# A change to a kernel

A Trainium2 kernel in raw Bass. Each change is traced through the code before it is run; then its result is given, and at the end why.

## The inputs

From the reference program:

~~~python
D_MODEL = 1024
BATCH = 1
SEQ = 512
DEPTH = 2
CHUNK = 64
Q_BLOCK = 128
EPS = 1e-6
ROPE_THETA = 10000.0
CONV_DIM = D_MODEL
CONV_W = 3
SSD_HEADS = 16
SSD_HEAD_DIM = 64
SSD_DIM = SSD_HEADS * SSD_HEAD_DIM
SSD_GROUPS = 2
SSD_STATE = 64
SSD_CONV_W = 4
SSD_CONV_DIM = SSD_DIM + 2 * SSD_GROUPS * SSD_STATE
IN_EVEN = 3 * CONV_DIM + SSD_DIM + SSD_CONV_DIM + SSD_HEADS
MIX_EVEN = CONV_DIM + SSD_DIM
DIFF_HEADS = 8
DIFF_HEAD_DIM = 64
D_FF = 2816
N_EXPERTS = 8
TOP_K = 2
MOE_BLOCK = 128
N_EVEN = (DEPTH + 1) // 2
N_ODD = DEPTH // 2
kernel_name = "hybrid_conv_ssd_diffattn_moe_trunk"
~~~

The reference program's inputs, by name, type and shape:

~~~text
x: float32 [1, 512, 1024]
even_norm_mix: float32 [1, 1024]
even_w_in: float32 [1, 1024, 5392]
even_conv_w: float32 [1, 3, 1024]
ssd_conv_w: float32 [1, 4, 1280]
ssd_conv_b: float32 [1, 1280]
ssd_dt_bias: float32 [1, 16]
ssd_a_log: float32 [1, 16]
ssd_d: float32 [1, 16]
ssd_norm_g: float32 [1, 1024]
even_w_out: float32 [1, 2048, 1024]
even_norm_ffn: float32 [1, 1024]
ffn_w_gate: float32 [1, 1024, 2816]
ffn_w_up: float32 [1, 1024, 2816]
ffn_w_down: float32 [1, 2816, 1024]
odd_norm_mix: float32 [1, 1024]
attn_w_qkv: float32 [1, 1024, 3072]
attn_q_norm: float32 [1, 64]
attn_k_norm: float32 [1, 64]
attn_lambda_q1: float32 [1, 64]
attn_lambda_k1: float32 [1, 64]
attn_lambda_q2: float32 [1, 64]
attn_lambda_k2: float32 [1, 64]
attn_sub_norm: float32 [1, 128]
attn_w_o: float32 [1, 1024, 1024]
odd_norm_ffn: float32 [1, 1024]
moe_w_router: float32 [1, 1024, 8]
moe_w_gate: float32 [1, 8, 1024, 2816]
moe_w_up: float32 [1, 8, 1024, 2816]
moe_w_down: float32 [1, 8, 2816, 1024]
~~~

## The kernel

This version passes the check below. Parts that the changes do not touch are left out, as marked.

~~~python
import math
import numpy as np
import concourse.bass as bass
from concourse import mybir
F32 = mybir.dt.float32
F32R = mybir.dt.float32r
BF16 = mybir.dt.bfloat16
I32 = mybir.dt.int32
U32 = mybir.dt.uint32
ALU = mybir.AluOpType
ACT = mybir.ActivationFunctionType
AX = mybir.AxisListType
P = 128
D = 1024
SEQ = 512
NT = SEQ // P
KD = D // P
EPS = 1e-6
LINE = 1024
INFO = 8
ROW = D + INFO
# ... lines 22 to 32 left out
FF = 2816
FT = FF // P
HALF_FT = FT // 2
HALF_UNITS = (HALF_FT + 1) // 2
E = 8
# ... lines 38 to 46 stand in the diff
WSLOTS = 4
S_CHUNKS = 6
S_RAW = 6
S_HL = 6
S_AHEAD = 5
S_UNITS = 3 * (FT // 4 * 4 + FT % 4)
# ... lines 53 to 75 left out
def build_trunk(nc, t, h_slots):
    base = (nc.sbuf_base + LINE - 1) // LINE * LINE
    top = nc.sbuf_usable_end
    def place(name, shape, dtype, offset):
        n = int(np.prod(shape[1:])) * 4
        assert base + offset + n <= top, (name, base + offset + n - top)
        return nc.alloc_sbuf_tensor_at(name, shape, dtype, offset=base + offset), offset + n
# ... lines 83 to 92 left out
    ident, o = place("ident", [P, P], F32, o)
# ... lines 94 to 149 left out
    h_tok, _ = place("h_tok", [P, NT, ROW], F32, 5 * NT * D * 4 - NT * INFO * 4)
    hT, _ = place("hT", [P, KD, SEQ], F32, 3 * NT * D * 4)
    sq_dump, _ = place("sq_dump", [P, D], F32, scratch)
    ps = nc.alloc_psum_tensor("ps", [P, 8, 512], F32)
# ... lines 154 to 219 left out
    for half in range(2):
# ... lines 221 to 241 left out
    top_i, o = place("top_i", [P, NT, 8], U32, o)
    pass_t, o = place("pass_t", [P, 2, 16], I32, o)
# ... lines 244 to 335 left out
        def token_out(g, u0, depth, source, between=None):
# ... lines 337 to 653 left out
        def turn_y(i, tile):
            if i in (2, 3) and tile in (1, 3):
                turn(1, 2 * i - 4 + tile // 2, lambda tt: zs[:, tt, :])
            if (i, tile) == (4, 0):
                turned_parts(1, NT - 1)
# ... lines 659 to 668 left out
        for half in range(2):
# ... lines 670 to 703 left out
        for half in range(2):
# ... lines 705 to 836 left out
        def turned_high(n, hi, u0, scale=1.0, last_two=None):
# ... lines 838 to 881 left out
        for tt in range(NT):
# ... lines 883 to 952 left out
        for half in range(2):
# ... lines 954 to 1071 left out
        def keep_hT(tt, halves=(0, 1)):
# ... lines 1073 to 1158 left out
        for half in range(2):
# ... lines 1160 to 1186 left out
    def _(dve):
        def turned_low(n, tt, hi, lo, scale=1.0):
# ... lines 1189 to 1245 left out
        for tt in range(NT):
# ... lines 1247 to 1309 left out
        half = slice(64, P)
# ... lines 1311 to 1414 left out
        for c in range(NT):
            for g in range(2):
                z = zs[:, c, 512 * g:512 * g + 512]
                ins = dve.scalar_tensor_tensor(z, z, stat[:, 48 + 2 * c + g:49 + 2 * c + g],
# ... lines 1419 to 1425 left out
        for half in range(2):
# ... lines 1427 to 1572 left out
        for tt in (0, 1):
# ... lines 1574 to 1600 left out
def build_experts(nc, out, h_slots, acc_evac, soft_end, x_sb, sem, place, ps, gain, gain_in, ident, ones, t_incl, stat,
                  w_slots, gate_in, up_in, down_in, rt, idx, top_i, pass_t, load_expert_round,
                  block, h_tok, h_made, norm_h, moe_ss, scratch, t_moe):
    CAP2 = CAP - P
    o = 4 * NT * D * 4
    xT, o = place("xT", [P, KD, CAP], F32, o)
    xT_next, o = place("xT_next", [P, KD, CAP], F32, o)
# ... lines 1608 to 1610 left out
    sum_rows2, o = place("sum_rows2", [P, D], F32, o)
# ... lines 1612 to 1617 left out
    y_rows, o = place("y_rows_sb", [P, D], F32, o)
    y_rows2, o = place("y_rows2_sb", [P, D], F32, o)
    assert o <= 8 * NT * D * 4
    first_info, o2 = place("first_info", [P, 2, INFO], F32, soft_end)
    pass_info, o2 = place("pass_info", [P, 4, 2], F32, o2)
    rest_info, o2 = place("rest_info", [P, 4, 2], F32, o2)
    out_rows = out[0]
    last_rows, _ = place("last_rows", [P, D], F32, scratch + 65536 - D * 4)
    last_sums, _ = place("last_sums", [P, D], F32, 5 * NT * D * 4 + 2 * D * 4)
# ... lines 1627 to 1641 stand in the diff
    s_x0_lo, _ = place("s_x0_lo", [P, KD, P], F32R, o_s)
    s_x_hi, s_x_lo = (s_x0_hi, s_x1_hi), (s_x0_lo, s_x1_lo)
# ... lines 1644 to 1648 left out
    more, end, first_more = cut(232, 8), cut(240, 8), cut(248, 8)
    slot_f, gate, iota_e, iota_w, ones8 = cut(256, 8), cut(264, 8), cut(272, 8), cut(280, 16), cut(296, 8)
    key, sorted_key = cut(304, 8), cut(312, 8)
    work, gdiff = cut(320, 64), cut(384, 12)
    pass_e, pos = cut(400, 8), cut(416, 8)
    width_e, base_e, delta_e, over = cut(424, 8), cut(432, 8), cut(440, 8), cut(600, 32)
    steps, first_e, back_no = cut(448, 128), cut(88, 8), cut(632, 8)
# ... lines 1656 to 1661 left out
    rows_got, pool_step = sem("rows_got"), sem("pool_step")
    x_turned, x_copied, xT_made = sem("x_turned"), sem("x_copied"), sem("xT_made")
    tile_done, silu_done, hid_made = sem("tile_done"), sem("silu_done"), sem("hid_made")
    down_done, acc_read = sem("down_done"), sem("acc_read")
    y_turned, y_copied = sem("y_turned"), sem("y_copied")
    first_in, info_got = sem("first_in"), sem("info_got")
    out_begun, sums_got, sums_made, sums_stored = sem("out_begun"), sem("sums_got"), sem("sums_made"), sem("sums_stored")
    places_ready, pick_made, picked = sem("places_ready"), sem("pick_made"), sem("picked")
    xT_started = sem("xT_started")
    s_in = [sem(f"s_in{i}") for i in range(S_RAW)]
    s_high, s_low, s_used = sem("s_high"), sem("s_low"), sem("s_used")
    s_x_high, s_x_low = sem("s_x_high"), sem("s_x_low")
    s_silu_done, s_hid_made, s_hid_turned = sem("s_silu_done"), sem("s_hid_made"), sem("s_hid_turned")
# ... lines 1675 to 1685 stand in the diff
        return (ROUNDS - s + WSLOTS - 1) // WSLOTS
    def chunk_units(r):
        return 4 if r < S_CHUNKS - 1 else FT % 4
    def gate_unit(t, r):
        return t * S_UNITS + sum(2 * chunk_units(q) + (chunk_units(q - 1) if q else 0) for q in range(r))
    def up_unit(t, r):
# ... lines 1692 to 1697 stand in the diff
        eng.wait_ge(s_high, u + 1)
        return eng.tensor_tensor(s_lo[u % S_HL][:], s_raw[u // 2 % S_RAW][:, u % 2, :], s_hi[u % S_HL][:].bitcast(F32),
# ... lines 1700 to 1703 left out
    def _(sp):
        def load_rows(w):
            sp.dma_start(x_rows[:], h_slots[bass.ds(w * CAP, P), :]).then_inc(rows_got, 16)
            sp.dma_start(x_rows2[0:CAP2, :], h_slots[bass.ds(w * CAP + P, CAP2), :]).then_inc(rows_got, 16)
        def load_small_rows(w):
            sp.dma_start(x_rows[:], h_slots[w * CAP:w * CAP + P, :]).then_inc(rows_got, 16)
        def load_small(t):
            w = WIDE + t
            e = sp.value_load(pass_t[0:1, 0, w:w + 1], min_val=0, max_val=E - 1)
            w_gate, w_up, w_down = t_moe
            def load(u, src, n):
# ... lines 1715 to 1721 stand in the diff
            for r in range(S_CHUNKS):
                c = slice(512 * r, min(512 * r + 512, FT * P))
                for u0, weight in ((gate_unit(t, r), w_gate), (up_unit(t, r), w_up)):
                    if r < S_CHUNKS - 1:
# ... lines 1726 to 1729 left out
                for q in ((r - 1,) if 1 <= r < S_CHUNKS - 1 else (r - 1, r) if r else ()):
                    for i in range(0, chunk_units(q), 2):
# ... lines 1732 to 1738 stand in the diff
        for w in range(WIDE):
            e = sp.value_load(pass_t[0:1, 0, w:w + 1], min_val=0, max_val=E - 1)
            for r in range(ROUNDS):
# ... lines 1742 to 1745 left out
                if r == WSLOTS:
                    if w == 0:
                        sp.wait_ge(scattered, 16 * 2 * NT)
                        sp.dma_start(first_info[:, 0, :], h_slots[0:P, D:ROW]).then_inc(first_in, 16)
                        sp.dma_start(first_info[0:CAP2, 1, :], h_slots[P:CAP, D:ROW]).then_inc(first_in, 16)
# ... lines 1751 to 1760 stand in the diff
                    sp.dma_start(out_rows[r * P:(r + 1) * P, :], x_sb[:, r, :]).then_inc(out_begun, 16)
        for t in range(SMALL):
            load_small(t)
        sp.wait_ge(extras_made, 1)
        n = n_extra(sp)
# ... lines 1766 to 1772 stand in the diff
                for r in range(ROUNDS):
                    sp.wait_ge(down_done, x * ROUNDS + (WIDE * ROUNDS + max(0, r - WSLOTS + 1)))
                    load_expert_round(sp, e, r, r % WSLOTS)
        sp.wait_ge(sums_stored, n * 32 + rows_through(E))
        sp.sem_inc(pool_step, 1)
    @block.tensor
    def _(pe):
# ... lines 1780 to 1786 left out
        for u in range(1, NT):
            mm = pe.matmul(ps[:, 7, 8 * u:32], ones[:], sel[:, 0:32 - 8 * u], start=False, stop=(u == NT - 1),
                           skip_group_check=True)
        mm.then_inc(ranked, 1)
        keep_clock(3, 0)
        pe.wait_ge(h_made, NT)
# ... lines 1793 to 1800 stand in the diff
        pe.sem_inc(x_turned, 2)
        def turn_x_main():
            for k in range(KD):
                mm = pe.transpose(ps[:, 6 + k // 4, (k % 4) * P:(k % 4 + 1) * P], x_rows[:, k * P:(k + 1) * P],
                                  ident[:])
            mm.then_inc(x_turned, 1)
        def turn_x_rest(bank=6):
# ... lines 1808 to 1810 left out
            mm.then_inc(x_turned, 1)
        def turn_y(lo, n, bank=6):
            for k in range(KD):
                mm = pe.transpose(ps[0:n, bank + k // 4, (k % 4) * P:(k % 4 + 1) * P], yT[:, k, lo:lo + n], ident[:])
            mm.then_inc(y_turned, 1)
        def hidden_tile(f, bank, s, width, first=False):
# ... lines 1817 to 1831 left out
        def main_pass(w, width):
            def hidden(f):
                u, g = w * ROUNDS + f // 2, w * FT + f
                s = u % WSLOTS
                if f % 2 == 0:
                    pe.wait_ge(gate_in[s], 16 * (u // WSLOTS + 1))
                    pe.wait_ge(up_in[s], 16 * (u // WSLOTS + 1))
                if g >= 3:
                    pe.wait_ge(hid_made, g - 2)
                hidden_tile(f, 3 + g % 3, s, width, g == 0)
            def down_round(r):
                u = w * ROUNDS + r
                pe.wait_ge(hid_made, w * FT + 2 * r + 2)
                pe.wait_ge(down_in[u % WSLOTS], 16 * (u // WSLOTS + 1))
                down(r, u % WSLOTS, width)
            if w:
                pe.wait_ge(xT_made, w + 1)
# ... lines 1849 to 1856 stand in the diff
                    pe.wait_ge(acc_read, w)
                    pe.wait_ge(x_copied, w * 2 + 2)
                    turn_y(0, P)
# ... lines 1860 to 1871 stand in the diff
            down_round(ROUNDS - 1)
        def small_pass(t):
            xh, xl = s_x_hi[t % 2], s_x_lo[t % 2]
            def products(out, sh, sl, u, cut, first, last):
                wh, wl = s_hi[u % S_HL][:, cut], s_lo[u % S_HL][:, cut]
# ... lines 1877 to 1883 stand in the diff
                    wait_low(pe, u0 + i)
                    for j in range(per):
# ... lines 1886 to 1905 stand in the diff
                pe.wait_ge(s_hid_low, g + 1)
                u0 = down_unit(t, r)
                for i in range(chunk_units(r)):
                    wait_low(pe, u0 + i)
                    c = slice(i * P, (i + 1) * P)
# ... lines 1911 to 1941 stand in the diff
                    if t >= 1:
# ... lines 1943 to 1957 stand in the diff
            for r in range(ROUNDS):
# ... lines 1959 to 1962 left out
                for f in (2 * r, 2 * r + 1):
                    if f >= 3:
                        pe.wait_ge(hid_made, x * FT + (WIDE * FT + f - 2))
                    hidden_tile(f, 3 + f % 3, s, CAP)
                pe.wait_ge(hid_made, x * FT + (WIDE * FT + 2 * r + 2))
                pe.wait_ge(down_in[s], there)
                down(r, s, CAP)
            pe.wait_ge(acc_read, x + (WIDE + 1))
# ... lines 1971 to 1978 left out
    def _(act):
# ... lines 1980 to 1982 left out
        for b in range(2):
            act.wait_ge(picked, b + 1)
            act.activation(xT[:, 3 * b:3 * b + 3, :], ps[:, b, 0:3 * CAP].rearrange("p (a b) -> p a b", a=3),
                           ACT.Copy).then_inc(xT_started, 1)
        def gate_act(f, bank):
            act.activation(silu_g[:, f % 2, :], ps[:, bank, 0:CAP], ACT.Silu).then_inc(silu_done, 1)
        def copy_y(dst, rows, gates, bank=6):
            for h in range(2):
# ... lines 1991 to 2009 stand in the diff
        made = [0]
        def high_parts(upto):
            while made[0] <= min(upto, SMALL * S_UNITS - 1):
                u = made[0]
                q = u // 2
                act.wait_ge(s_in[q % S_RAW], 16 * (q // S_RAW + 1))
                if u in (0, 3):
                    act.wait_ge(down_done, WIDE * ROUNDS - 1 + u // 3)
                if u >= S_HL:
                    act.wait_ge(s_used, u - S_HL + 1)
                act.activation(s_hi[u % S_HL][:], s_raw[q % S_RAW][:, u % 2, :], ACT.Copy).then_inc(s_high, 1)
                made[0] += 1
        def small_pass(t):
            def hidden_high(r):
# ... lines 2024 to 2030 stand in the diff
                high_parts(up_unit(t, r) - 1 + S_AHEAD)
                if r == 0 and t >= 1:
                    small_y_copy(t - 1, y_rows)
                if r >= 1:
                    hidden_high(r - 1)
# ... lines 2036 to 2054 stand in the diff
            act.wait_ge(info_got, infos_through(w + 1))
            if w < E - 1:
                act.wait_ge(sums_made, sums_through(w))
            for h in range(2):
                act.activation(dst[:, 512 * h:512 * h + 512], ps[:, h, :], ACT.Copy,
                               scale=pass_info[:, w % 3, 1:2]).then_inc(s_y_copied, 1)
        for w in range(WIDE):
            for f in range(FT):
# ... lines 2063 to 2066 left out
                gate_act(f, 3 + g % 3)
                if f == 4 and w >= 1:
# ... lines 2069 to 2075 stand in the diff
        small_y_copy(SMALL - 1, last_rows)
        act.wait_ge(extras_made, 1)
        n = n_extra(act)
        with act.Fori(0, EXTRA) as x:
            with act.If(x < n):
                for f in range(FT):
                    act.wait_ge(tile_done, x * FT + (WIDE * FT + f + 1))
                    act.wait_ge(hid_made, x * FT + (WIDE * FT + f - 1))
                    gate_act(f, 3 + f % 3)
                act.wait_ge(y_turned, x * 2 + (2 * WIDE + 1))
                act.wait_ge(info_got, x * 2 + (infos_through(E) + 2))
                act.wait_ge(sums_made, x * 2 + sums_through(E))
# ... lines 2088 to 2091 left out
    def _(pool):
# ... lines 2093 to 2096 left out
        for j in range(2 * NT):
            pool.indirect_dma_start(h_slots, bass.IndirectOffsetOnAxis(ap=slot_i[:, j:j + 1], axis=0),
                                    h_tok[:, j % NT, :], None).then_inc(scattered, 16)
# ... lines 2100 to 2107 left out
        def add(sums, got, n):
            pool.tensor_tensor(sums[0:n, :], sums[0:n, :], got[0:n, :], ALU.add).then_inc(sums_made, 1)
        pool.wait_ge(out_begun, 16 * NT)
        for w in range(E - 1):
            pool.wait_ge(info_got, infos_through(w + 1))
# ... lines 2113 to 2119 stand in the diff
                pool.wait_ge(y_copied, 2 * w + 1)
                add(sum_rows, y_rows, P)
                pool.wait_ge(y_copied, 2 * w + 2)
                add(sum_rows2, y_rows2, CAP2)
                pool.wait_ge(sums_made, 2 * w + 2)
# ... lines 2125 to 2133 stand in the diff
        with pool.Fori(0, EXTRA) as x:
            with pool.If(x < n):
                pool.wait_ge(info_got, x * 2 + (infos_through(E) + 2))
                pool.wait_ge(sums_stored, x * 32 + rows_through(E - 1))
                pool.sem_inc(pool_step, 1)
# ... lines 2139 to 2145 stand in the diff
                pool.sem_inc(pool_step, 1)
                send(sum_rows, pass_info, 3, P)
                send(sum_rows2, rest_info, 3, CAP2)
        pool.wait_ge(sums_stored, n * 32 + rows_through(E - 1))
# ... lines 2150 to 2155 left out
    def _(dve):
# ... lines 2157 to 2173 left out
        dve.scalar_tensor_tensor(key, cnt, float(E), back_no, ALU.mult, ALU.add)
        dve.tensor_tensor(work[:, 0:32], rank, sel, ALU.mult)
# ... lines 2176 to 2185 stand in the diff
        dve.drain()
        dve.reduce_sum(mine, w3, AX.X)
        dve.wait_ge(places_ready, 1)
        dve.drain()
        for tt in range(NT):
            ins = dve.tensor_scalar(pick[:, tt, :], place_no[:], mine[:, tt:tt + 1], None, ALU.is_equal)
        ins.then_inc(pick_made, 1)
        dve.tensor_tensor(work.rearrange("p (e j) -> p e j", e=8), key.unsqueeze(1).to_broadcast([P, 8, 8]),
                          key.unsqueeze(2).to_broadcast([P, 8, 8]), ALU.is_gt)
# ... lines 2195 to 2211 stand in the diff
        dve.tensor_tensor_scan(end, ones8, more, 0.0, ALU.mult, ALU.add)
        dve.drain()
# ... lines 2214 to 2219 stand in the diff
        dve.tensor_tensor(delta_e, delta_e, width_e, ALU.subtract)
        dve.drain()
        dve.tensor_tensor(delta_e, delta_e, base_e, ALU.subtract)
# ... lines 2223 to 2226 left out
        dve.sem_inc(x_copied, 2)
# ... lines 2228 to 2287 left out
        def main_info(w):
            if w >= 3:
                dve.wait_ge(sums_stored, rows_through(w - 2))
            read_info(pass_info, w % 3, x_rows[:, D:ROW], P, w * CAP)
# ... lines 2292 to 2296 left out
        def copy_x_main(dst):
            for h in range(2):
                ins = dve.tensor_copy(dst[:, 4 * h:4 * h + 4, 0:P],
                                      ps[:, 6 + h, :].rearrange("p (a b) -> p a b", a=4))
            ins.then_inc(x_copied, 1)
        def copy_x_rest(dst, bank=6):
            return dve.tensor_copy(dst[:, :, P:CAP], ps[:, bank, 0:KD * CAP2].rearrange("p (a b) -> p a b", a=KD))
        def copy_acc():
# ... lines 2305 to 2307 left out
            dve.drain().then_inc(acc_read, 1)
        def small_x_low(t):
            for h in range(2):
                dve.wait_ge(s_x_high, 2 * t + h + 1)
                dve.tensor_tensor(s_x_lo[t % 2][:, 4 * h:4 * h + 4, :], ps[:, 6 + h, :].rearrange("p (a b) -> p a b", a=4),
                                  s_x_hi[t % 2][:, 4 * h:4 * h + 4, :].bitcast(F32), ALU.subtract).then_inc(s_x_low, 1)
# ... lines 2314 to 2319 left out
        def small_pass(t):
            def hidden_low(r):
# ... lines 2322 to 2328 stand in the diff
                n = 512 if r < S_CHUNKS - 1 else 256
                if t == 0 and r == 0:
# ... lines 2331 to 2336 left out
                low_parts(up_unit(t, r) + chunk_units(r) - 1 + S_AHEAD)
                dve.wait_ge(s_used, up_unit(t, r) + chunk_units(r))
# ... lines 2339 to 2347 stand in the diff
                    low_parts(down_unit(t, r - 1) + S_AHEAD)
# ... lines 2349 to 2354 stand in the diff
                dve.wait_ge(s_y_copied, 2 * (SMALL - 1) + h + 1)
                c = slice(512 * h, 512 * h + 512)
                dve.tensor_tensor(last_sums[:, c], last_rows[:, c], last_sums[:, c], ALU.add).then_inc(last_made, 1)
        for w in range(WIDE):
            for f in range(FT):
# ... lines 2360 to 2366 stand in the diff
                        dve.wait_ge(first_in, 32)
# ... lines 2368 to 2379 stand in the diff
                dve.tensor_copy(xT[:], xT_next[:]).then_inc(xT_made, 1)
                dve.wait_ge(down_done, (w + 1) * ROUNDS)
                copy_acc()
        for t in range(SMALL):
            small_pass(t)
# ... lines 2385 to 2393 stand in the diff
                read_info(pass_info, 3, x_rows[:, D:ROW], P, extra_no)
                dve.tensor_scalar(extra_no, extra_no, -float(P), None, ALU.add)
                dve.drain()
                read_info(rest_info, 3, x_rows2[:, D:ROW], CAP2, extra_no)
                dve.tensor_scalar(extra_no, extra_no, -float(CAP2), None, ALU.add)
                dve.drain()
                for f in range(FT):
                    dve.wait_ge(silu_done, x * FT + (WIDE * FT + f + 1))
# ... lines 2402 to 2440 left out
~~~

## The check

Each version is built for the chip and then run in the instruction-level simulator with its race detector on. The run must end, and the outputs must be finite and agree with the reference within bounds. A version can fail by a data race, a semaphore race, a deadlock, NaN or inf, wrong values, a read of memory that it has not written, or a refusal by the build. The simulator fills memory that was never written with NaN and refuses most reads of bytes that still belong to an earlier tile.

## Change 1, to the kernel above

~~~diff
--- before.py
+++ after.py
@@ -38,9 +38,10 @@
 GROUP = 32
 CAP = 160
 FREE = 132
-SMALL = 3
+SMALL = 4
 WIDE = E - SMALL
-WIDTHS = (CAP,) + (FREE,) * (WIDE - 1) + (P,) * SMALL
+RESTS = WIDE + 1
+RANK_WIDTHS = (CAP,) + (FREE,) * WIDE + (P,) * (SMALL - 1)
 EXTRA = 7
 MAXPASS = E + EXTRA
 ROUNDS = FT // 2
@@ -1627,15 +1628,19 @@
     place_no, o3 = place("place_no", [P, CAP], F32, scratch + 49152)
     pick, _ = place("pick", [P, NT, CAP], F32, o3)
     w_home = (scratch, scratch + 24576, NT * D * 4 + 24576, NT * D * 4)
-    s_raw = [place(f"s_raw{i}", [P, 2, 1024], F32, w_home[(3, 0)[i // 3]] + 8192 * (i % 3))[0] for i in range(S_RAW)]
-    s_hi = [place(f"s_hi{i}", [P, 1024], F32R, w_home[1 + i // 3] + 8192 * (i % 3))[0] for i in range(S_HL)]
-    s_lo = [place(f"s_lo{i}", [P, 1024], F32R, w_home[1 + i // 3] + 8192 * (i % 3) + 4096)[0] for i in range(S_HL)]
+    s_raw = [place(f"s_raw{i}", [P, 2, 1024], F32, w_home[i // 3] + 8192 * (i % 3))[0] for i in range(S_RAW)]
+    s_hi = [place(f"s_hi{i}", [P, 1024], F32R, w_home[2 + i // 3] + 8192 * (i % 3))[0] for i in range(S_HL)]
+    s_lo = [place(f"s_lo{i}", [P, 1024], F32R, w_home[2 + i // 3] + 8192 * (i % 3) + 4096)[0] for i in range(S_HL)]
     s_silu, o_s = place("s_silu", [P, 2, 512], F32, 4 * NT * D * 4)
     s_hid, o_s = place("s_hid", [P, 2, 512], F32, o_s)
+    xT_rest, o_s = place("xT_rest", [P, KD, CAP2], F32, o_s)
     assert o_s <= 4 * NT * D * 4 + 2 * KD * CAP * 4
     s_hid_hi, o_s = place("s_hid_hi", [P, 2, 512], F32R, o_hid)
     s_hid_lo, o_s = place("s_hid_lo", [P, 2, 512], F32R, o_s)
     s_x1_hi, o_s = place("s_x1_hi", [P, KD, P], F32R, o_s)
+    rest_silu, o_s = place("rest_silu", [P, 2, P], F32, o_s)
+    rest_hid, o_s = place("rest_hid", [P, P], F32, o_s)
+    rest_hidT, o_s = place("rest_hidT", [P, 2, P], F32, o_s)
     assert o_s <= o_hid + (FT + 2) * CAP * 4
     s_x1_lo, _ = place("s_x1_lo", [P, KD, P], F32R, scratch + 65536 - D * 4)
     s_x0_hi, o_s = place("s_x0_hi", [P, KD, P], F32R, 8 * NT * D * 4)
@@ -1675,11 +1680,13 @@
     s_hid_high, s_hid_low = sem("s_hid_high"), sem("s_hid_low")
     s_y_copied, last_got, last_made = sem("s_y_copied"), sem("last_got"), sem("last_made")
     def rows_through(w):
-        return 32 * min(w, WIDE) + 16 * max(0, w - WIDE)
+        return 32 * min(w, RESTS) + 16 * max(0, w - RESTS)
     def infos_through(w):
-        return 2 * min(w, WIDE) + max(0, w - WIDE)
+        return 2 * min(w, RESTS) + max(0, w - RESTS)
     def sums_through(w):
-        return 2 * min(w, WIDE) + max(0, min(w, E - 1) - WIDE)
+        return 2 * min(w, RESTS) + max(0, min(w, E - 1) - RESTS)
+    def small_x_turned(t):
+        return 2 * WIDE + 1 + t + min(t, 1)
     def main_uses(s):
         return (WIDE * ROUNDS - s + WSLOTS - 1) // WSLOTS
     def extra_uses(s):
@@ -1692,6 +1699,12 @@
         return gate_unit(t, r) + chunk_units(r)
     def down_unit(t, r):
         return up_unit(t, r + 1) + chunk_units(r + 1) if r + 1 < S_CHUNKS else (t + 1) * S_UNITS - chunk_units(r)
+    def chunk_banks(t, r):
+        return (4, 5) if t == 0 or r % 2 == 0 else (2, 3)
+    def turned_bank(t, r):
+        return 6 if t == 0 else 6 + r % 2
+    def same_banks(t, r):
+        return (t == 0 and r > 0) or (t == 1 and r == 0)
     def wait_low(eng, u):
         eng.wait_ge(s_low, u + 1)
     def low_part(eng, u):
@@ -1715,7 +1728,9 @@
                 q = u // 2
                 if q in (0, 3):
                     sp.wait_ge(down_done, WIDE * ROUNDS - 3 + q // 3)
-                if q >= S_RAW:
+                if q >= S_RAW and 2 * (q - S_RAW) < S_UNITS:
+                    sp.wait_ge(s_used, 2 * (q - S_RAW) + 2)
+                elif q >= S_RAW:
                     wait_low(sp, 2 * (q - S_RAW) + 1)
                 sp.dma_start(s_raw[q % S_RAW][:].rearrange("p a (b n) -> p (a b) n", n=n),
                              src.rearrange("(k p) n -> p k n", p=P)).then_inc(s_in[q % S_RAW], 16)
@@ -1732,7 +1747,7 @@
                         b = 4 * q + i
                         load(down_unit(t, q) + i, w_down[e, b * P:(b + 2) * P, :], D)
                 if r == 0 and t + 1 < SMALL:
-                    sp.wait_ge(x_turned, 2 * WIDE + t + 1)
+                    sp.wait_ge(x_turned, small_x_turned(t))
                     sp.wait_ge(info_got, infos_through(w + 1))
                     load_small_rows(w + 1)
         sp.wait_ge(order_made, 1)
@@ -1751,10 +1766,7 @@
                     else:
                         sp.wait_ge(info_got, infos_through(w + 1))
                     sp.wait_ge(x_turned, w * 2 + 2)
-                    if w + 1 < WIDE:
-                        load_rows(w + 1)
-                    else:
-                        load_small_rows(w + 1)
+                    load_rows(w + 1)
                 if w == 1 and r < NT:
                     if r == 0:
                         sp.wait_ge(acc_evac, 48)
@@ -1766,7 +1778,7 @@
         with sp.Fori(0, EXTRA) as x:
             with sp.If(x < n):
                 e = sp.value_load(pass_t[0:1, 0, bass.ds(x + E, 1)], min_val=0, max_val=E - 1)
-                sp.wait_ge(x_turned, x * 2 + (2 * WIDE + SMALL))
+                sp.wait_ge(x_turned, x * 2 + (2 * RESTS + SMALL - 1))
                 sp.wait_ge(info_got, x * 2 + infos_through(E))
                 load_rows(x + E)
                 sp.wait_ge(s_used, SMALL * S_UNITS)
@@ -1793,8 +1805,8 @@
         pe.wait_ge(pick_made, 1)
         for k in range(KD):
             for tt in range(NT):
-                mm = pe.matmul(ps[:, k // 3, (k % 3) * CAP:(k % 3 + 1) * CAP], h_tok[:, tt, k * P:(k + 1) * P],
-                               pick[:, tt, :], start=(k % 3 == 0 and tt == 0), stop=(tt == NT - 1),
+                mm = pe.matmul(ps[:, k // 3, (k % 3) * CAP:(k % 3) * CAP + FREE], h_tok[:, tt, k * P:(k + 1) * P],
+                               pick[:, tt, 0:FREE], start=(k % 3 == 0 and tt == 0), stop=(tt == NT - 1),
                                skip_group_check=True)
             if k % 3 == 2 or k == KD - 1:
                 mm.then_inc(picked, 1)
@@ -1849,8 +1861,11 @@
             else:
                 pe.wait_ge(xT_started, 2)
             for r in range(ROUNDS):
-                if r == 7 and w + 1 < WIDE:
-                    pe.wait_ge(x_copied, w * 2 + 3)
+                if r == 8:
+                    if w + 1 < WIDE:
+                        pe.wait_ge(x_copied, w * 2 + 3)
+                    else:
+                        pe.wait_ge(s_x_low, 2)
                 hidden(2 * r)
                 hidden(2 * r + 1)
                 if r == 1 and w >= 1:
@@ -1860,12 +1875,12 @@
                 if r == 2 and w >= 1:
                     pe.wait_ge(y_copied, w * 2 - 1)
                     turn_y(P, CAP2)
-                if r == 5:
+                if r == 6:
                     if w >= 1:
                         pe.wait_ge(y_copied, w * 2)
-                    pe.wait_ge(rows_got, w * 32 + (32 if w + 1 < WIDE else 16))
+                    pe.wait_ge(rows_got, 32 * (w + 1))
                     turn_x_main()
-                if r == 7 and w + 1 < WIDE:
+                if r == 8:
                     turn_x_rest()
                 if r >= 1:
                     down_round(r - 1)
@@ -1877,7 +1892,26 @@
                 pe.matmul(out, sh, wh, start=first, stop=False, skip_group_check=True)
                 pe.matmul(out, sh, wl, start=False, stop=False, skip_group_check=True)
                 return pe.matmul(out, sl, wh, start=False, stop=last, skip_group_check=True)
-            def hidden_cols(u0, r, bank, then=None):
+            def rest_hidden(u, r, i, half):
+                n = 512 if r < S_CHUNKS - 1 else 256
+                for a in range(2):
+                    for j in range(1024 // n):
+                        k = 1024 // n * (i - 1 + a) + j
+                        for c in range(n // P):
+                            mm = pe.matmul(ps[GROUP * c:GROUP * c + GROUP, (3, 7)[half], 0:P], xT_rest[:, k, :],
+                                           s_raw[u // 2 % S_RAW][:, a, n * j + P * c:n * j + P * c + P],
+                                           start=(k == 0), stop=(k == KD - 1), skip_group_check=True)
+                return mm
+            def rest_down(u, r, i):
+                for a in range(2):
+                    f = i - 1 + a
+                    for c in range(4):
+                        mm = pe.matmul(ps[GROUP * c:GROUP * c + GROUP, 2, 0:256],
+                                       rest_hidT[:, r % 2, GROUP * f:GROUP * f + GROUP],
+                                       s_raw[u // 2 % S_RAW][:, a, 256 * c:256 * c + 256],
+                                       start=(r == 0 and f == 0), stop=(4 * r + f == FT - 1), skip_group_check=True)
+                return mm
+            def hidden_cols(u0, r, bank, half, then=None):
                 n = 512 if r < S_CHUNKS - 1 else 256
                 per = 1024 // n
                 for i in range(chunk_units(r)):
@@ -1886,20 +1920,23 @@
                         k = per * i + j
                         mm = products(ps[:, bank, 0:n], xh[:, k, :], xl[:, k, :], u0 + i, slice(n * j, n * j + n),
                                       k == 0, k == KD - 1)
+                    if t == 0 and i % 2 == 1:
+                        mm = rest_hidden(u0 + i, r, i, half)
                     mm.then_inc(s_used, 1)
-                    if then and i == min(2, chunk_units(r) - 1):
+                    if then and i == (chunk_units(r) - 1 if t == 0 else min(2, chunk_units(r) - 1)):
                         then()
             def turn_hidden(r):
                 g = t * S_CHUNKS + r
                 pe.wait_ge(s_hid_made, g + 1)
                 if g >= 2:
                     pe.wait_ge(s_hid_low, g - 1)
-                if t == 0 and r < 2:
-                    pe.wait_ge(y_copied, 2 * WIDE - 1 + r)
                 if r == 2 or r == 3:
                     pe.wait_ge(s_x_low, 2 * min(t + 2, SMALL))
+                if t == 0:
+                    m = GROUP * chunk_units(r)
+                    pe.transpose(ps[:, 3, 2 * P:2 * P + m], rest_hid[0:m, :], ident[0:m, 0:m])
                 for b in range(chunk_units(r)):
-                    mm = pe.transpose(ps[:, 6 + r % 2, b * P:(b + 1) * P], s_hid[:, r % 2, b * P:(b + 1) * P], ident[:])
+                    mm = pe.transpose(ps[:, turned_bank(t, r), b * P:(b + 1) * P], s_hid[:, r % 2, b * P:(b + 1) * P], ident[:])
                 mm.then_inc(s_hid_turned, 1)
             def down_rows(r, then=None):
                 g = t * S_CHUNKS + r
@@ -1911,31 +1948,38 @@
                     for h in range(2):
                         mm = products(ps[:, h, :], s_hid_hi[:, r % 2, c], s_hid_lo[:, r % 2, c], u0 + i,
                                       slice(512 * h, 512 * h + 512), r == 0 and i == 0, 4 * r + i == FT - 1)
+                    if t == 0 and i % 2 == 1:
+                        mm = rest_down(u0 + i, r, i)
                     mm.then_inc(s_used, 1)
                     if then and i == 1:
                         then()
             pe.wait_ge(s_x_low, 2 * t + 2)
+            if t == 0:
+                pe.wait_ge(x_copied, 2 * WIDE + 1)
             for r in range(S_CHUNKS):
                 g = t * S_CHUNKS + r
-                gate_bank, up_bank = (4, 5) if r % 2 == 0 else (2, 3)
-                if g >= 2:
+                gate_bank, up_bank = chunk_banks(t, r)
+                if same_banks(t, r):
+                    pe.wait_ge(s_silu_done, g)
+                    pe.wait_ge(s_hid_made, g)
+                elif g >= 2:
                     pe.wait_ge(s_silu_done, g - 1)
+                if t == 1 and r == 1:
+                    pe.wait_ge(y_copied, 2 * WIDE + 1)
+                hidden_cols(gate_unit(t, r), r, gate_bank, 0, (lambda: turn_hidden(r - 1)) if r else None)
                 if t == 0 and r == 1:
-                    pe.wait_ge(acc_read, WIDE)
-                hidden_cols(gate_unit(t, r), r, gate_bank, (lambda: turn_hidden(r - 1)) if r else None)
+                    pe.wait_ge(y_copied, 2 * WIDE - 1)
+                    turn_y(P, CAP2, 0)
                 if g >= 2:
                     pe.wait_ge(s_hid_made, g - 1)
-                hidden_cols(up_unit(t, r), r, up_bank)
+                hidden_cols(up_unit(t, r), r, up_bank, 1)
                 if t == 0 and r == 0:
                     pe.wait_ge(acc_read, WIDE)
-                    pe.wait_ge(s_x_low, 2)
-                    turn_y(0, P)
+                    turn_y(0, P, 0)
                 if t == 0 and r == 1:
-                    pe.wait_ge(y_copied, 2 * WIDE - 1)
-                    pe.wait_ge(s_hid_low, 1)
-                    turn_y(P, CAP2)
-                if r == 2 and t + 1 < SMALL:
-                    pe.wait_ge(rows_got, 32 * (WIDE - 1) + 16 * (t + 2))
+                    pe.wait_ge(y_copied, 2 * WIDE)
+                if r == 2 and 0 < t < SMALL - 1:
+                    pe.wait_ge(rows_got, 32 * WIDE + 16 * (t + 1))
                     pe.wait_ge(s_hid_low, g)
                     turn_x_main()
                 if r == 1:
@@ -1943,15 +1987,19 @@
                         pe.wait_ge(s_y_copied, 2 * t)
                 if r >= 1:
                     down_rows(r - 1, (lambda: turn_hidden(r)) if r == S_CHUNKS - 1 else None)
+                if t == 0 and r == 2:
+                    pe.wait_ge(rows_got, 32 * WIDE + 16)
+                    pe.wait_ge(s_hid_made, 3)
+                    turn_x_main()
             down_rows(S_CHUNKS - 1)
         for w in range(WIDE):
-            main_pass(w, WIDTHS[w])
+            main_pass(w, FREE)
         for t in range(SMALL):
             small_pass(t)
         def extra_pass(x):
             pe.wait_ge(s_y_copied, 2 * SMALL)
-            pe.wait_ge(rows_got, x * 32 + (32 * WIDE + 16 * SMALL))
-            pe.wait_ge(y_copied, x * 2 + 2 * WIDE)
+            pe.wait_ge(rows_got, x * 32 + (32 * RESTS + 16 * (SMALL - 1)))
+            pe.wait_ge(y_copied, x * 2 + 2 * RESTS)
             turn_x_main()
             turn_x_rest(3)
             pe.wait_ge(xT_made, x + (WIDE + 1))
@@ -1991,19 +2039,19 @@
                 ins = act.activation(dst[0:rows, 512 * h:512 * h + 512], ps[0:rows, bank + h, :], ACT.Copy,
                                      scale=gates[0:rows, :])
             ins.then_inc(y_copied, 1)
-        def copy_wide_main(w):
+        def copy_wide_main(w, bank=6):
             act.wait_ge(y_turned, 2 * w + 1)
             act.wait_ge(info_got, infos_through(w + 1))
             if w >= 1:
                 act.wait_ge(sums_made, 2 * w - 1)
-            copy_y(y_rows, P, pass_info[:, w % 3, 1:2])
-        def copy_wide_rest(w):
+            copy_y(y_rows, P, pass_info[:, w % 3, 1:2], bank)
+        def copy_wide_rest(w, bank=6):
             act.wait_ge(y_turned, 2 * w + 2)
             if w >= 1:
                 act.wait_ge(sums_made, 2 * w)
-            copy_y(y_rows2, CAP2, rest_info[:, w % 3, 1:2])
+            copy_y(y_rows2, CAP2, rest_info[:, w % 3, 1:2], bank)
         def small_x_high(t):
-            act.wait_ge(x_turned, 2 * WIDE + t + 1)
+            act.wait_ge(x_turned, small_x_turned(t))
             for h in range(2):
                 act.activation(s_x_hi[t % 2][:, 4 * h:4 * h + 4, :], ps[:, 6 + h, :].rearrange("p (a b) -> p a b", a=4),
                                ACT.Copy).then_inc(s_x_high, 1)
@@ -2024,7 +2072,10 @@
                 g = t * S_CHUNKS + r
                 n = chunk_units(r) * P
                 act.wait_ge(s_hid_turned, g + 1)
-                act.activation(s_hid_hi[:, r % 2, 0:n], ps[:, 6 + r % 2, 0:n], ACT.Copy).then_inc(s_hid_high, 1)
+                if t == 0:
+                    m = GROUP * chunk_units(r)
+                    act.activation(rest_hidT[:, r % 2, 0:m], ps[:, 3, 2 * P:2 * P + m], ACT.Copy)
+                act.activation(s_hid_hi[:, r % 2, 0:n], ps[:, turned_bank(t, r), 0:n], ACT.Copy).then_inc(s_hid_high, 1)
             for r in range(S_CHUNKS):
                 g = t * S_CHUNKS + r
                 n = 512 if r < S_CHUNKS - 1 else 256
@@ -2036,19 +2087,36 @@
                 act.wait_ge(s_used, up_unit(t, r))
                 if g >= 2:
                     act.wait_ge(s_hid_made, g - 1)
-                act.activation(s_silu[:, r % 2, 0:n], ps[:, (4, 2)[r % 2], 0:n], ACT.Silu).then_inc(s_silu_done, 1)
+                if t == 0:
+                    m = GROUP * chunk_units(r)
+                    act.activation(rest_silu[0:m, r % 2, :], ps[0:m, 3, 0:P], ACT.Silu)
+                act.activation(s_silu[:, r % 2, 0:n], ps[:, chunk_banks(t, r)[0], 0:n], ACT.Silu).then_inc(s_silu_done, 1)
+                if t == 0 and r == 1:
+                    copy_wide_rest(WIDE - 1, 0)
+                if t == 1 and r == 0:
+                    rest_y_copy()
                 high_parts(up_unit(t, r) + chunk_units(r) - 1 + S_AHEAD)
                 if t == 0 and r == 0:
-                    copy_wide_main(WIDE - 1)
-                if t == 0 and r == 1:
-                    copy_wide_rest(WIDE - 1)
-                if r == 2 and t + 1 < SMALL:
+                    copy_wide_main(WIDE - 1, 0)
+                if r == 2 and 0 < t < SMALL - 1:
                     small_x_high(t + 1)
                 if r == S_CHUNKS - 1:
                     high_parts(down_unit(t, r - 1) + S_AHEAD)
                     hidden_high(r)
                 if r >= 1:
                     high_parts(down_unit(t, r - 1) + chunk_units(r - 1) - 1 + S_AHEAD)
+                if t == 0 and r == 2:
+                    small_x_high(1)
+        def rest_y_copy():
+            act.wait_ge(info_got, infos_through(RESTS))
+            act.wait_ge(sums_made, 2 * WIDE)
+            for c in range(4):
+                ins = act.activation(y_rows2[0:GROUP, 256 * c:256 * c + 256], ps[GROUP * c:GROUP * c + GROUP, 2, 0:256],
+                                     ACT.Copy)
+            ins.then_inc(y_copied, 1)
+            act.wait_ge(y_copied, 2 * WIDE + 1)
+            act.activation(y_rows2[0:CAP2, :], y_rows2[0:CAP2, :], ACT.Copy, scale=rest_info[0:CAP2, WIDE % 3, 1:2]
+                           ).then_inc(y_copied, 1)
         def small_y_copy(t, dst):
             w = WIDE + t
             act.wait_ge(s_used, (t + 1) * S_UNITS)
@@ -2069,7 +2137,7 @@
                     copy_wide_main(w - 1)
                 if f == 6 and w >= 1:
                     copy_wide_rest(w - 1)
-                if f == 12 and w + 1 == WIDE:
+                if f == 14 and w + 1 == WIDE:
                     small_x_high(0)
         for t in range(SMALL):
             small_pass(t)
@@ -2113,7 +2181,7 @@
             if w:
                 pool.wait_ge(sums_stored, rows_through(w))
             fetch(sum_rows, pass_info, w % 3, P)
-            if w < WIDE:
+            if w < RESTS:
                 fetch(sum_rows2, rest_info, w % 3, CAP2)
             pool.wait_ge(sums_got, rows_through(w + 1))
             if w < WIDE:
@@ -2125,9 +2193,12 @@
             else:
                 pool.wait_ge(s_y_copied, 2 * (w - WIDE + 1))
                 add(sum_rows, y_rows, P)
+                if w < RESTS:
+                    pool.wait_ge(y_copied, 2 * RESTS)
+                    add(sum_rows2, y_rows2, CAP2)
                 pool.wait_ge(sums_made, sums_through(w + 1))
             send(sum_rows, pass_info, w % 3, P)
-            if w < WIDE:
+            if w < RESTS:
                 send(sum_rows2, rest_info, w % 3, CAP2)
         pool.wait_ge(extras_made, 1)
         n = n_extra(pool)
@@ -2139,7 +2210,7 @@
                 fetch(sum_rows, pass_info, 3, P)
                 fetch(sum_rows2, rest_info, 3, CAP2)
                 pool.wait_ge(sums_got, x * 32 + (rows_through(E - 1) + 32))
-                pool.wait_ge(y_copied, x * 2 + (2 * WIDE + 2))
+                pool.wait_ge(y_copied, x * 2 + (2 * RESTS + 2))
                 add(sum_rows, y_rows, P)
                 add(sum_rows2, y_rows2, CAP2)
                 pool.wait_ge(sums_made, x * 2 + (sums_through(E) + 2))
@@ -2176,10 +2247,12 @@
         dve.drain()
         dve.max(sorted_key, key)
         dve.drain()
-        dve.tensor_scalar(first_e, key, sorted_key[:, 0:1], None, ALU.is_equal)
+        dve.tensor_scalar(first_e, key, sorted_key[:, 1:2], None, ALU.is_equal)
         dve.max_index(top_i[:, 0, :], sorted_key, key)
         dve.drain()
-        dve.tensor_copy(pass_t[:, 0, 0:E], top_i[:, 0, :])
+        dve.tensor_copy(pass_t[:, 0, 0:WIDE], top_i[:, 0, 1:WIDE + 1])
+        dve.tensor_copy(pass_t[:, 0, WIDE:WIDE + 1], top_i[:, 0, 0:1])
+        dve.tensor_copy(pass_t[:, 0, RESTS:E], top_i[:, 0, RESTS:E])
         dve.drain().then_inc(order_made, 1)
         w3 = work[:, 0:32].rearrange("p (t e) -> p t e", t=NT)
         dve.tensor_tensor(w3, w3, first_e.unsqueeze(1).to_broadcast([P, NT, E]), ALU.mult)
@@ -2195,17 +2268,17 @@
         dve.drain()
         dve.reduce_sum(pos, work.rearrange("p (e j) -> p e j", e=8), AX.X)
         dve.drain()
-        dve.memset(width_e, float(WIDTHS[-1]))
+        dve.memset(width_e, float(RANK_WIDTHS[-1]))
         for p in range(E - 1):
-            if WIDTHS[p] > WIDTHS[p + 1]:
-                dve.tensor_scalar(more, pos, p + 0.5, float(WIDTHS[p] - WIDTHS[p + 1]), ALU.is_lt, ALU.mult)
+            if RANK_WIDTHS[p] > RANK_WIDTHS[p + 1]:
+                dve.tensor_scalar(more, pos, p + 0.5, float(RANK_WIDTHS[p] - RANK_WIDTHS[p + 1]), ALU.is_lt, ALU.mult)
                 dve.drain()
                 dve.tensor_tensor(width_e, width_e, more, ALU.add)
                 dve.drain()
         dve.tensor_tensor(first_more, cnt, width_e, ALU.subtract)
         dve.drain()
         dve.tensor_scalar(more, first_more, 0.0, None, ALU.is_gt)
-        for k in range(1, (SEQ - WIDTHS[-1] + CAP - 1) // CAP):
+        for k in range(1, (SEQ - RANK_WIDTHS[-1] + CAP - 1) // CAP):
             dve.drain()
             dve.scalar_tensor_tensor(more, first_more, float(CAP * k), more, ALU.is_gt, ALU.add)
         dve.drain()
@@ -2214,6 +2287,12 @@
         dve.tensor_tensor(first_more, end, more, ALU.subtract)
         dve.tensor_copy(extra_i, end[:, 7:8])
         dve.tensor_scalar(base_e, pos, float(CAP), None, ALU.mult)
+        dve.tensor_scalar(key, pos, 0.5, float(CAP * (WIDE + 1)), ALU.is_lt, ALU.mult)
+        dve.tensor_scalar(sorted_key, pos, WIDE + 0.5, -float(CAP), ALU.is_lt, ALU.mult)
+        dve.drain()
+        dve.tensor_tensor(base_e, base_e, key, ALU.add)
+        dve.drain()
+        dve.tensor_tensor(base_e, base_e, sorted_key, ALU.add)
         dve.drain()
         dve.tensor_scalar(delta_e, first_more, float(CAP), float(E * CAP), ALU.mult, ALU.add)
         dve.drain()
@@ -2322,7 +2401,7 @@
                 g = t * S_CHUNKS + r
                 n = chunk_units(r) * P
                 dve.wait_ge(s_hid_high, g + 1)
-                dve.tensor_tensor(s_hid_lo[:, r % 2, 0:n], ps[:, 6 + r % 2, 0:n], s_hid_hi[:, r % 2, 0:n].bitcast(F32),
+                dve.tensor_tensor(s_hid_lo[:, r % 2, 0:n], ps[:, turned_bank(t, r), 0:n], s_hid_hi[:, r % 2, 0:n].bitcast(F32),
                                   ALU.subtract).then_inc(s_hid_low, 1)
             for r in range(S_CHUNKS):
                 g = t * S_CHUNKS + r
@@ -2339,9 +2418,12 @@
                 dve.wait_ge(s_silu_done, g + 1)
                 if g >= 2:
                     dve.wait_ge(s_hid_turned, g - 1)
-                dve.tensor_tensor(s_hid[:, r % 2, 0:n], ps[:, (5, 3)[r % 2], 0:n], s_silu[:, r % 2, 0:n], ALU.mult
+                if t == 0:
+                    m = GROUP * chunk_units(r)
+                    dve.tensor_tensor(rest_hid[0:m, :], ps[0:m, 7, 0:P], rest_silu[0:m, r % 2, :], ALU.mult)
+                dve.tensor_tensor(s_hid[:, r % 2, 0:n], ps[:, chunk_banks(t, r)[1], 0:n], s_silu[:, r % 2, 0:n], ALU.mult
                                   ).then_inc(s_hid_made, 1)
-                if r == 2 and t + 1 < SMALL:
+                if r == 2 and 0 < t < SMALL - 1:
                     small_x_low(t + 1)
                     main_info(WIDE + t + 1)
                 if r == S_CHUNKS - 1:
@@ -2349,6 +2431,9 @@
                     hidden_low(r)
                 if r >= 1:
                     low_parts(down_unit(t, r - 1) + chunk_units(r - 1) - 1 + S_AHEAD)
+                if t == 0 and r == 2:
+                    small_x_low(1)
+                    main_info(WIDE + 1)
         def add_last_rows():
             dve.wait_ge(last_got, 16)
             for h in range(2):
@@ -2360,7 +2445,7 @@
                 g = w * FT + f
                 dve.wait_ge(silu_done, g + 1)
                 weigh_up(f, 3 + g % 3)
-                if f == 12 and w + 1 < WIDE:
+                if f == 14 and w + 1 < WIDE:
                     dve.wait_ge(x_turned, w * 2 + 3)
                     copy_x_main(xT_next)
                     if w == 0:
@@ -2368,12 +2453,16 @@
                         read_info(pass_info, 0, first_info[:, 0, :], P, 0)
                         read_info(rest_info, 0, first_info[:, 1, :], CAP2, P)
                     main_info(w + 1)
-                if f == 12 and w + 1 == WIDE:
+                if f == 14 and w + 1 == WIDE:
                     small_x_low(0)
                     main_info(WIDE)
-                if f == 16 and w + 1 < WIDE:
+                if f == 18:
                     dve.wait_ge(x_turned, w * 2 + 4)
-                    copy_x_rest(xT_next).then_inc(x_copied, 1)
+                    if w + 1 < WIDE:
+                        copy_x_rest(xT_next).then_inc(x_copied, 1)
+                    else:
+                        dve.tensor_copy(xT_rest[:], ps[:, 6, 0:KD * CAP2].rearrange("p (a b) -> p a b", a=KD)
+                                        ).then_inc(x_copied, 1)
                     rest_of_info(w + 1)
             if w + 1 < WIDE:
                 dve.drain()
@@ -2385,9 +2474,9 @@
         n = n_extra(dve)
         with dve.Fori(0, EXTRA) as x:
             with dve.If(x < n):
-                dve.wait_ge(x_turned, x * 2 + (2 * WIDE + SMALL + 1))
+                dve.wait_ge(x_turned, x * 2 + (2 * RESTS + SMALL))
                 copy_x_main(xT)
-                dve.wait_ge(x_turned, x * 2 + (2 * WIDE + SMALL + 2))
+                dve.wait_ge(x_turned, x * 2 + (2 * RESTS + SMALL + 1))
                 copy_x_rest(xT, 3).then_inc(x_copied, 1)
                 dve.drain().then_inc(xT_made, 1)
                 dve.wait_ge(sums_stored, x * 32 + rows_through(E - 1))
~~~

### Trace

**Step 1. Inventory, in diff order.**
- Constants: SMALL=4, WIDE=4, RESTS=5, RANK_WIDTHS=(160,132,132,132,132,128,128,128).
- Placement: `s_raw` in homes 0,1; `s_hi`/`s_lo` in homes 2,3; new `xT_rest`, `rest_silu`, `rest_hid`, `rest_hidT`.
- Counters: `rows_through`, `infos_through`, `sums_through`, `small_x_turned`; bank helpers.
- SP: raw-slot reuse waits on `s_used`; `load_rows` for every main pass; extra constants.
- PE: pick narrowed to 132 columns; x turns moved to r 6 and 8; `rest_hidden` (banks 3,7), `rest_down` (bank 2), transpose into bank 3; last `turn_y` in banks 0,1; x(1) turned at the end of t=0 r=2.
- ACT: rest silu, `rest_hidT`, `rest_y_copy`, bank arguments.
- Pool: RESTS in place of WIDE.
- DVE: pass order, `base_e`, rest product, `xT_rest` copy, constants.

**Step 2. Space and overlays.** `s_silu` and `s_hid` take 8192 bytes and `xT_rest` 1024, so 9216 against 10240. It lies in `xT_next` (5120..10240), last read by DVE's own `tensor_copy(xT[:], xT_next[:])` at the end of w=2. In the `o_hid` region: 12288+1024+512+1024=14848, limit 15360. The first writer there is ACT's rest silu after `s_used`, which follows the last `down_round`. `rest_hidT` may lie under `last_sums`, depending on unseen placements. It is used only in t=0, and the fetch of the last sums, unseen, presumably follows earlier stores.

**Step 3. Weight homes.** There are 44 main units. `down_done` 41 frees unit 40 (slot 0), 42 frees slot 1, 43 slot 2, 44 slot 3. SP waits 41 and 42 for raw q=0 and 3; ACT waits 43 and 44 for u=0 and 3. These match homes 0,1,2,3.

**Step 4. Can a raw slot be reloaded under `rest_hidden`?** q=6 now waits `s_used` 2. The rest matmul of a pair precedes the odd unit's increment (`mm = rest_hidden(...)`, then `mm.then_inc(s_used, 1)`), so slot 0 is free. The branch covers q-6<33, all of t=0. The ahead distance of 5 units needs `s_used` at u-11 at most, so there is no cycle.

**Step 5. Pass order and slots.** `pass_t` is ranks 1,2,3,4,0,5,6,7. `base_e`: rank 0 gives 0+800-160=640=4·160; rank 1 gives 0; rank 4 gives 480; rank 5 gives 800. These are the pass positions. `first_e` uses `sorted_key[:, 1:2]`, rank 1, which is pass 0. `key` and `sorted_key` are reused after their visible readers; drains stand between each write and add.

**Step 6. Columns 132..159 unwritten by the pick.** ACT copies `ps[:, b, 0:3 * CAP]`, including stale columns, and `gate_act` reads 0:CAP with 132 written. Do they reach a used result? `main_pass(w, FREE)` multiplies 132 columns. The rest rows 4..31 of such a pass hold no token, a situation passes 1 and later already had. What remains is whether those PSUM columns were ever written; the earlier phases are left out. This stays a small risk.

**Step 7. x counters.** `x_turned`: 2, then 3..10 over four passes, x(1) 11, x(2) 12, x(3) 13. `small_x_turned` gives 9,11,12,13; the extra wait is 10+3=13. `rows_got`: 32·4=128, then 144,160,176; the first extra waits 208. `x_copied`: 2+6=8, and `xT_rest` makes 9=2·WIDE+1, waited before t=0.
At w=3, r=8, PE waits `s_x_low` 2 before turning the rest into bank 6. ACT and DVE supply it at f=14, whose tile is issued in r=7. DVE at f=18 waits `x_turned` 10, issued at r=8. It moves.

**Step 8. Bank 3 in t=0: ACT silu read beside PE's transpose?** After gate(r), `turn_hidden(r-1)` writes `ps[:, 3, 2 * P:...]` while ACT could read `ps[0:m, 3, 0:P]`. ACT runs `hidden_high(r-1)` first, and that has `act.wait_ge(s_hid_turned, g + 1)`, so the silu comes after the transpose. For r=5 the transpose waits `s_hid_made` 6, after both silus. ACT's read of the transposed columns ends before `s_hid_high`, then `s_hid_low`, which `down_rows(r-1)` awaits before gate(r+1).
The transpose clears bank 3's bits, but t=0 calls `then` at the last unit, after k=7. The sums are closed.

**Step 9. Banks 4,5,6,7.** gate(r) waits `s_silu_done` g and `s_hid_made` g, so 4,5,7 are read out. Bank 6 alone takes the turned chunks; `turn_hidden(r)` follows `down_rows(r-1)`, which waited `s_hid_low` r. x(1) turns after `s_hid_low` 2 and `s_hid_made` 3; `turn_hidden(2)` waits `s_x_low` 4. DVE reaches `small_x_low(1)` after low parts that need only units of `down_rows(1)`, issued earlier.

**Step 10. Single `rest_hid`.** DVE for r=1 overwrites it after `s_silu_done` 2, and ACT gives that after waiting `s_hid_turned` 1. Ordered likewise for every r. `rest_hidT` of parity r is rewritten after `turn_hidden(r)`, itself after `down_rows(r-2)`.

**Step 11. Rest arithmetic.** lhsT [128,32] and moving [128,128] give [32,128] at partitions 32c; `start` at k=0 clears only bank × quadrant, as the Trainium skill states in "PSUM — Partial Sum Buffer". k=per·(i-1+a)+j matches the raw halves since all unit bases are even. For r=5: n=256, per=4, k=0..7, m=64. `rest_down` accumulates 4r+f from 0 to 21 in bank 2, clear of t=0's banks (4,5), after `acc_read`. Starts at 0/32/64/96 are legal tile columns per "TensorE: Matmul & The Clock Gate".

**Step 12. Output side.** `turn_y(0,P,0)` follows `acc_read` 4; ACT copies it (`y_copied` 7); the rest is turned after 7, copied to 8; PE waits 8 before `down_rows(0)`. `rest_y_copy` increments to 9, waits 9, scales to 10. PE waits 9 before t=1's bank 2. Pool waits 10; `sums_made` goes 8,9,10, equal to `sums_through(5)`. `rest_info` slot 4%3=1 was filled at w=3, f=18. ACT's waits there need only sums 8 from pass 3, which needs `y_copied` 8.

**Step 13. Later small passes.** t=1 r=0 reuses 4,5 behind `same_banks`. x(2) and x(3) are turned at t=1,2; `s_x1_lo` shares `last_rows`, written only after `s_used` 264. `main_info(7)` waits 160 stored, which needs pass 4's sends, fed in t=1. Extra `y_turned` starts at 2·WIDE=8, matching; `y_copied` at 10. PE's closing lines of the extra pass are left out; a stale count there cannot be judged.

**Step 14. Weighing.** No printed line gives a fault. The riskiest new access is the bank 3 transpose beside ACT's silu read, closed by the `s_hid_turned` wait in `hidden_high`. Remaining doubts are the unseen extra-pass lines, stale columns 132..159, and builder handling of fp32 column tiles. The forecast is a pass.

Verdict before the run: it passes the check (chance of passing: 76 in 100).

### Result

The version passed the check. It also gave the right result on a Trainium2 chip.

## Why change 1 passed

A near version failed with a data race:

~~~text
PsumBankConflict: PSUM bank conflict (core 0): Activation READ(ps) and the earlier PE WRITE(ps) both use PSUM bank 3, partitions 0-31, and nothing orders them: the earlier instruction is PE instruction #6917 and engine Activation is only synchronized with PE instructions through #6904.
Prior Instruction I-13029 :  PE Matmult out=[dt.float32@ps_set+1664:[[4096, 32], [1, 128]]] in=[dt.float32@s_raw2_8947_set:[[2048, 128], [1, 128]], dt.float32@xT_rest_8965_set:[[256, 128], [1, 32]]] start_tensor_calc=True stop_tensor_calc=False tile_size=(128, 32) tile_position=(0, 0) 
[cut]
~~~

From that version to this one (the hunks that bear on the fault; 7 others are left out):

~~~diff
--- before.py
+++ after.py
@@ -1702,4 +1702,6 @@
     def chunk_banks(t, r):
         return (4, 5) if t == 0 or r % 2 == 0 else (2, 3)
+    def turned_bank(t, r):
+        return 6 if t == 0 else 6 + r % 2
     def same_banks(t, r):
         return (t == 0 and r > 0) or (t == 1 and r == 0)
@@ -1897,5 +1899,5 @@
                         k = 1024 // n * (i - 1 + a) + j
                         for c in range(n // P):
-                            mm = pe.matmul(ps[GROUP * c:GROUP * c + GROUP, 3, P * half:P * half + P], xT_rest[:, k, :],
+                            mm = pe.matmul(ps[GROUP * c:GROUP * c + GROUP, (3, 7)[half], 0:P], xT_rest[:, k, :],
                                            s_raw[u // 2 % S_RAW][:, a, n * j + P * c:n * j + P * c + P],
                                            start=(k == 0), stop=(k == KD - 1), skip_group_check=True)
@@ -1937,5 +1937,5 @@
                     pe.transpose(ps[:, 3, 2 * P:2 * P + m], rest_hid[0:m, :], ident[0:m, 0:m])
                 for b in range(chunk_units(r)):
-                    mm = pe.transpose(ps[:, 6 + r % 2, b * P:(b + 1) * P], s_hid[:, r % 2, b * P:(b + 1) * P], ident[:])
+                    mm = pe.transpose(ps[:, turned_bank(t, r), b * P:(b + 1) * P], s_hid[:, r % 2, b * P:(b + 1) * P], ident[:])
                 mm.then_inc(s_hid_turned, 1)
             def down_rows(r, then=None):
@@ -1968,4 +1968,7 @@
                     pe.wait_ge(y_copied, 2 * WIDE + 1)
                 hidden_cols(gate_unit(t, r), r, gate_bank, 0, (lambda: turn_hidden(r - 1)) if r else None)
+                if t == 0 and r == 1:
+                    pe.wait_ge(y_copied, 2 * WIDE - 1)
+                    turn_y(P, CAP2, 0)
                 if g >= 2:
                     pe.wait_ge(s_hid_made, g - 1)
@@ -1973,11 +1976,8 @@
                 if t == 0 and r == 0:
                     pe.wait_ge(acc_read, WIDE)
-                    pe.wait_ge(s_x_low, 2)
-                    turn_y(0, P)
+                    turn_y(0, P, 0)
                 if t == 0 and r == 1:
-                    pe.wait_ge(y_copied, 2 * WIDE - 1)
-                    pe.wait_ge(s_hid_low, 1)
-                    turn_y(P, CAP2)
-                if r == 2 and t + 1 < SMALL:
+                    pe.wait_ge(y_copied, 2 * WIDE)
+                if r == 2 and 0 < t < SMALL - 1:
                     pe.wait_ge(rows_got, 32 * WIDE + 16 * (t + 1))
                     pe.wait_ge(s_hid_low, g)
@@ -1988,4 +1988,8 @@
                 if r >= 1:
                     down_rows(r - 1, (lambda: turn_hidden(r)) if r == S_CHUNKS - 1 else None)
+                if t == 0 and r == 2:
+                    pe.wait_ge(rows_got, 32 * WIDE + 16)
+                    pe.wait_ge(s_hid_made, 3)
+                    turn_x_main()
             down_rows(S_CHUNKS - 1)
         for w in range(WIDE):
@@ -2415,8 +2421,8 @@
                 if t == 0:
                     m = GROUP * chunk_units(r)
-                    dve.tensor_tensor(rest_hid[0:m, :], ps[0:m, 3, P:2 * P], rest_silu[0:m, r % 2, :], ALU.mult)
+                    dve.tensor_tensor(rest_hid[0:m, :], ps[0:m, 7, 0:P], rest_silu[0:m, r % 2, :], ALU.mult)
                 dve.tensor_tensor(s_hid[:, r % 2, 0:n], ps[:, chunk_banks(t, r)[1], 0:n], s_silu[:, r % 2, 0:n], ALU.mult
                                   ).then_inc(s_hid_made, 1)
-                if r == 2 and t + 1 < SMALL:
+                if r == 2 and 0 < t < SMALL - 1:
                     small_x_low(t + 1)
                     main_info(WIDE + t + 1)
~~~

In t=0, ACT's `act.activation(rest_silu[0:m, r % 2, :], ps[0:m, 3, 0:P], ACT.Silu)` waits through `act.wait_ge(s_used, up_unit(t, r))` for the gate half, and no other wait before it covers that chunk's up half, so it can run while PE already computes the up half. `ps[GROUP * c:GROUP * c + GROUP, (3, 7)[half], 0:P]` sends that half to bank 7.

The near version used `3, P * half:P * half + P`. The write in its message, at 1664 = 3·512+128, is the up half. Source `s_raw2` with `start_tensor_calc=True` fits only unit 5 of t=0, r=0. The reader is likely that chunk's rest silu; the message names only an Activation read.

Separate columns do not help: the message and the PSUM skill page both go by bank and partitions, and the page describes a hardware error with wrong read data. The near version on a chip: not run.

Bank 7 had to be free. `turned_bank` keeps turned chunks of t=0 in bank 6, both `turn_y` calls of t=0 write banks 0 and 1, and x(1) is turned after r=2 behind `pe.wait_ge(s_hid_made, 3)`. `turn_hidden(2)` waits `s_x_low` 4 before up(3) writes bank 7 again. DVE's read of bank 7 ends before gate(r+1), through `pe.wait_ge(s_hid_made, g)`. ACT's bank 3 read ends before it too, through `s_silu_done`.

The trace in hindsight. The forecast was right. Steps 8 and 9 decided it, but only in part: step 8 tests the silu against the transpose in bank 3 and never against the up half, the access that failed in the near version. Step 9 does close reuse of bank 7.

Step 4 is false in "needs `s_used` at u-11 at most": for even u=2q the wait is 2(q-6)+2 = u-10. The margin still holds.

Steps 2, 6 and 13 rested on left-out lines: the place of `o_hid`, earlier writes to columns 132 to 159, and the extra pass's closing lines. The pass settles that the run met no refused read there and that the column tiles build. It does not show that the extra pass's body was run.

To carry over. When a change adds a second matmul group beside one that another engine reads, compare them by PSUM bank and partitions, not columns, and check what the reader's wait leaves PE free to issue. If the group moves to another bank, check every other user of that bank in the same phase.
